# A change to a kernel

A Trainium2 kernel in raw Bass. Each change is traced through the code before it is run; then its result is given, and at the end why.

## The inputs

From the reference program:

~~~python
D_MODEL = 1024
BATCH = 1
SEQ = 1024
DEPTH = 1
DEC_BATCH = 1
DEC_SEQ = 1024
PAST_LEN = 128
N_HEADS_A = 8
HEAD_DIM_A = 64
DILATED_CONFIGS = ((128, 1), (512, 4), (2048, 16))
N_HEADS_B = 8
Q_LORA_RANK = 256
KV_LORA_RANK = 128
QK_NOPE_DIM = 64
QK_ROPE_DIM = 32
V_HEAD_DIM = 64
WIDTH_A = N_HEADS_A * HEAD_DIM_A
WIDTH_B = N_HEADS_B * V_HEAD_DIM
MIX_WIDTH = WIDTH_A + WIDTH_B
IN_PROJ_WIDTH = 3 * WIDTH_A + Q_LORA_RANK + KV_LORA_RANK + QK_ROPE_DIM
D_FF = 2816
CONV_WIDTH = 3
ROPE_THETA = 10000.0
EPS = 1e-6
Q_BLOCK = 128
NEG = -1e30
kernel_name = "hymba_dilated_mla_convffn_encoder"
_drawn_inputs = setup_inputs
def setup_inputs(seed: int = 0) -> dict:
    key = jax.random.key(seed)
    ks = jax.random.split(key, 20)
    f32 = jnp.float32
    def w(k, shape, fan_in):
        return jax.random.normal(k, shape, f32) * (fan_in ** -0.5)
    def gain(k, shape):
        return 1.0 + 0.1 * jax.random.normal(k, shape, f32)
    return {
        "x_prompt": jax.random.normal(ks[0], (BATCH, SEQ, D_MODEL), f32),
        "x_sample": jax.random.normal(ks[1], (DEC_BATCH, DEC_SEQ, D_MODEL), f32),
        "g_attn": gain(ks[2], (DEPTH, D_MODEL)),
        "w_in": w(ks[3], (DEPTH, D_MODEL, IN_PROJ_WIDTH), D_MODEL),
        "g_q_lora": gain(ks[4], (DEPTH, Q_LORA_RANK)),
        "w_uq": w(ks[5], (DEPTH, Q_LORA_RANK, N_HEADS_B * (QK_NOPE_DIM + QK_ROPE_DIM)), Q_LORA_RANK),
        "g_kv_lora": gain(ks[6], (DEPTH, KV_LORA_RANK)),
        "w_ukv": w(ks[7], (DEPTH, KV_LORA_RANK, N_HEADS_B * (QK_NOPE_DIM + V_HEAD_DIM)), KV_LORA_RANK),
        "g_out_a": gain(ks[8], (DEPTH, WIDTH_A)),
        "g_out_b": gain(ks[9], (DEPTH, WIDTH_B)),
        "w_o": w(ks[10], (DEPTH, MIX_WIDTH, D_MODEL), MIX_WIDTH),
        "g_ffn": gain(ks[11], (DEPTH, D_MODEL)),
        "w_up": w(ks[12], (DEPTH, D_MODEL, 2 * D_FF), D_MODEL),
        "w_conv": w(ks[13], (DEPTH, CONV_WIDTH, 2 * D_FF), CONV_WIDTH),
        "b_conv": 0.02 * jax.random.normal(ks[14], (DEPTH, 2 * D_FF), f32),
        "w_down": w(ks[15], (DEPTH, D_FF, D_MODEL), D_FF),
        "g_final": gain(ks[16], (D_MODEL,)),
    }
def setup_inputs(seed=0):
    import zlib
    import numpy as np
    out = dict(_drawn_inputs(seed))
    spreads = {}
    factors = {'b_conv': 5.052}
    for name, (base, spread) in spreads.items():
        noise = np.random.default_rng([zlib.crc32(name.encode()), seed]).standard_normal(out[name].shape)
        drawn = base * np.exp(spread * noise) if base else spread * noise
        out[name] = __import__('jax').numpy.asarray(drawn.astype(out[name].dtype))
    for name, factor in factors.items():
        out[name] = (out[name] * factor).astype(out[name].dtype)
    return out
~~~

## The kernel

This version passes the check below. Parts that the changes do not touch are left out, as marked.

~~~python
from contextlib import ExitStack
import concourse.bass as bass
from concourse import mybir
ALU = mybir.AluOpType
ACT = mybir.ActivationFunctionType
AXX = mybir.AxisListType.X
F32 = mybir.dt.float32
F32R = mybir.dt.float32r
BF16 = mybir.dt.bfloat16
P = 128
N_SEQ = 2
S = 1024
D = 1024
NT = S // P
NK = D // P
HEADS = 8
HA = 64
ROT = 32
HB = HA + ROT
WA = HEADS * HA
RQ, RKV = 256, 128
RC = RQ + RKV
F = 2816
NCH = F // (2 * P)
COL = 256
EPS = 1e-6
NEG_HUGE = -1e30
MASK_W = 2 * S - P
SCALE_A = float(HA) ** -0.5
SCALE_B = float(HB) ** -0.5
U_C, U_QK, U_V = 2, 4, 2
U_IN = U_C + U_QK + U_V
U_O = D // COL
U_ALL = U_IN + U_O
KV_COLS = RKV + ROT
EV_SEQ = (U_ALL - U_C) * NT
ROT_SEQ = (2 + U_QK) * NT
PHASES = 6
ENGINES = 4
LO_CREDIT = 2
EV_CREDIT = 4
YA_CREDIT = 2
def encoder_kernel(nc: bass.Bass, x_seqs, g_attn, w_in, g_q, w_uq, g_kv, w_ukv, g_out, w_o, g_ffn,
                   w_up, conv_wb, w_down, g_final, ident, stack_ident, cos_a, sin_a, cos_b, sin_b,
                   log_count, out):
    with ExitStack() as ctx:
        used = set()
        def place(name, shape, dt, offset_kb):
            return nc.alloc_sbuf_tensor_at(name, shape, dt, offset=BASE + int(offset_kb * 1024))
        def sem(name):
            return ctx.enter_context(nc.semaphore(name))
        BASE = 16512
        R_O, R_C, R_Q, R_X, R_REST = 3.5, 35.5, 67.5, 131.5, 195.5
        idn = place("idn", [P, P], F32, 0)
# ... lines 55 to 61 left out
        nm = place("nm", [P, 4], F32, 3.15625)
        den = place("den", [P, 2, NT], F32, 3.1875)
        rden = place("rden", [P, 4], F32, 3.25)
# ... lines 65 to 86 left out
        pt_hi = [place(f"pt_hi{i}", [P, NT, 2 * P], F32R, R_X + 16 * i) for i in range(2)]
        pt_lo = [place(f"pt_lo{i}", [P, NT, 2 * P], F32R, R_X + 16 * i + 8) for i in range(2)]
# ... lines 89 to 109 left out
        NUQ, NUKV = HEADS * HB, HEADS * 2 * HA
# ... lines 111 to 137 left out
        pair = [ctx.enter_context(nc.psum_tensor(f"pair{i}", [P, 2 * 512], F32)) for i in range(4)]
        def bank(i):
            return pair[i // 2][:, 512 * (i % 2):512 * (i % 2) + 512]
# ... lines 141 to 153 left out
        s_sc, s_max, s_nm, s_pr = sem("scores_ready"), sem("row_max"), sem("minus_max_ready"), sem("probs_ready")
        s_pt, s_pthi, s_ptlo = sem("probs_transposed"), sem("pt_hi_split"), sem("pt_lo_split")
        s_pv, s_ot, s_rden = sem("pv_ready"), sem("ot_evicted"), sem("rden_ready")
        s_mi, s_mihi, s_mid = sem("misc_bank_filled"), sem("misc_hi_split"), sem("misc_bank_free")
        s_vhi, s_vlo = sem("v_hi_split"), sem("v_lo_split")
# ... lines 159 to 167 left out
        def await_(eng, semaphore, value):
            eng.wait_ge(semaphore, value)
            eng.sem_inc(s_passed, 1)
        def begin(eng, s, ph):
            eng.wait_ge(s_phase, s * (PHASES * ENGINES) + ph * ENGINES)
        def end(eng):
            eng.drain().then_inc(s_phase, 1)
        ROUND = {0: 0, 1: 1, 3: 2, 5: 3}
        OSUM = {2: 0, 4: 1, 6: 2, 7: 3}
        @block.sync
        def _(sp):
            def begin_sp(s, ph):
                begin(sp, s, ph)
                sp.sem_inc(s_passed, 1)
# ... lines 182 to 191 left out
            with sp.Fori(0, N_SEQ) as s:
# ... lines 193 to 211 left out
                def stage(h, src, dst, width, n):
                    if n == "v":
                        sp.dma_start(dst[n][:], src[:, :, bass.ds(h * width, width)]).then_inc(s_st[n], 16)
                        return
                    for i in range(2):
                        if width == HA:
                            to, t = dst[n][:, :, i * HA:(i + 1) * HA], slice(0, NT)
                        else:
                            t = slice(i * NT // 2, (i + 1) * NT // 2)
                            to = dst[n][:, t, :]
                        sp.dma_start(to, src[:, t, bass.ds(h * width, width)]).then_inc(s_st[n], 16)
                def attention(mixer, src_q, src_k, src_v, dst, width):
                    pr0 = s * HEADS + mixer * (HEADS // 2)
                    srcs = dict(q=(src_q, width), k=(src_k, width), v=(src_v, HA))
                    for n in "qkv":
                        stage(0, srcs[n][0], dst, srcs[n][1], n)
                    await_(sp, s_mi, pr0 * 16 + 2)
                    stage(1, srcs["q"][0], dst, srcs["q"][1], "q")
                    await_(sp, s_mi, pr0 * 16 + 4)
                    stage(1, srcs["k"][0], dst, srcs["k"][1], "k")
                    await_(sp, s_vlo, pr0 * 2 + 1)
                    stage(1, srcs["v"][0], dst, srcs["v"][1], "v")
                    with sp.Fori(0, HEADS // 2 - 1) as j:
                        for e in range(2):
                            h2 = j * 2 + e + 2
                            await_(sp, s_mi, (pr0 + j) * 16 + 4 + 8 * e + 2)
                            stage(h2, srcs["q"][0], dst, srcs["q"][1], "q")
                            await_(sp, s_vlo, (pr0 + j) * 2 + e + 2)
                            stage(h2, srcs["v"][0], dst, srcs["v"][1], "v")
                            await_(sp, s_mi, (pr0 + j) * 16 + 4 + 8 * e + 6)
                            stage(h2, srcs["k"][0], dst, srcs["k"][1], "k")
# ... lines 243 to 263 left out
                def slot_free(u):
                    await_(sp, s_ulo, s * (6 * NCH) + u - 2)
                def load_up(b, c, slot):
                    col = (b % 2) * F + (b // 2) * P
                    sp.dma_start(ust[slot][:].rearrange("p (k n) -> p k n", k=NK),
                                 w_up_v[:, :, bass.ds(c * (2 * P) + col, P)]).then_inc(s_ust[slot], 16)
                def load_taps(b, c):
                    sp.dma_start(cw[b][:], conv_wb[:, bass.ds(c * 16 + 4 * b, 4)]).then_inc(s_cw[b], 16)
                def load_down(f, c, slot):
                    sp.dma_start(ust[slot][:], w_down[bass.ds(c * (2 * P) + f * P, P), :]).then_inc(s_ust[slot], 16)
# ... lines 274 to 298 left out
        def _(pe):
            def product(dst, passes):
                n = len(passes)
                for i, (lhs, rhs) in enumerate(passes):
                    mm = pe.matmul(dst, lhs, rhs, start=(i == 0), stop=(i == n - 1))
                return mm
            def transpose_tile(src, dst):
                for k in range(NK):
                    tr = pe.transpose(dst[:, k * P:(k + 1) * P], src[:, k * P:(k + 1) * P], idn[:])
                tr.then_inc(s_tr, 1)
            def unit(t, whi, wlo, n, dst):
                tok = slice(t * P, (t + 1) * P)
                passes = []
                for k in range(NK):
                    passes += [(at_hi[:, k, tok], whi[:, k, 0:n]), (at_hi[:, k, tok], wlo[:, k, 0:n]),
                               (at_lo[:, k, tok], whi[:, k, 0:n])]
                product(dst[:, 0:n], passes).then_inc(s_mm, 1)
            pe.wait_ge(s_const, 16 * 4)
            with pe.Fori(0, N_SEQ) as s:
# ... lines 318 to 347 left out
                def attention(mixer, prep_q, prep_k, score_passes, v2, ot, prob, st):
                    pr0 = s * HEADS + mixer * (HEADS // 2)
                    def scores(e, t):
                        q = slice(t * P, (t + 1) * P)
                        for half in range(2):
                            k = slice(half * 512, half * 512 + 512)
                            mm = product(pair[t % 2][:, k], score_passes(e, q, k))
                        mm.then_inc(s_sc, 1)
                    def round_(r, pr, m, heads_staged):
                        pe.wait_ge(s_mid, pr * 16 + m)
                        if r % 2 == 0:
                            pe.wait_ge(s_st["q" if r < 2 else "k"], heads_staged * 32)
                        (prep_q if r < 2 else prep_k)(r % 2)
                    def pv(e, g, pr):
                        i = 8 * e + 2 * g + 1
                        pe.wait_ge(s_ptlo, pr * 32 + 2 * i + 2 + LO_CREDIT)
                        if g == 0:
                            pe.wait_ge(s_vlo, pr * 2 + e + 1)
                        pe.wait_ge(s_ot, pr * 8 + 4 * e + g)
                        passes = []
                        for k in range(NT):
                            passes += [(v2[e][:, k, :], pt_hi[g % 2][:, k, :]), (v2[e][:, k, :], pt_lo[g % 2][:, k, :])]
                        product(bank(6)[:, 0:2 * P], passes).then_inc(s_pv, 1)
                    def osum(e, g, pr, m):
                        pe.wait_ge(s_ot, pr * 8 + 4 * e + g + 1)
                        pe.wait_ge(s_mid, pr * 16 + m)
                        for i in range(2):
                            mm = pe.matmul(bank(7)[:, i * HA:(i + 1) * HA], ot[:, i * P:(i + 1) * P], stk[:],
                                           start=True, stop=True)
                        mm.then_inc(s_mi, 1)
                    def head(e, pr, last):
                        m0 = 4 + 8 * e
                        for t in range(NT):
                            i = 8 * e + t
                            pe.wait_ge(s_pr, pr * 16 + i + 1)
                            for hb in range(2):
                                pe.wait_ge(s_ptlo, pr * 32 + 2 * i + hb - 1 + LO_CREDIT)
                                for k in range(4):
                                    c = (4 * hb + k) * P
                                    tr = pe.transpose(bank(4 + hb)[:, k * P:(k + 1) * P], prob[t % 2][:, c:c + P], idn[:])
                                tr.then_inc(s_pt, 1)
                            if t + 2 < NT:
                                scores(e, t + 2)
                            elif not last:
                                if t + 2 == NT:
                                    pe.wait_ge(s_mid, pr * 16 + m0 + 6)
                                scores(1 - e, t + 2 - NT)
                            if t in ROUND and not last:
                                round_(ROUND[t], pr, m0 + t, pr * 2 + e + 2)
                            if t % 2 == 1:
                                pv(e, t // 2, pr)
                            if t in OSUM:
                                m = m0 + (OSUM[t] if last else t)
                                osum(e, OSUM[t], pr, m)
                    def heads(pr, last):
                        head(0, pr, False)
                        head(1, pr, last)
                    for r in range(4):
                        round_(r, pr0, r, pr0 * 2 + 1)
                    pe.wait_ge(s_mid, pr0 * 16 + 4)
                    scores(0, 0)
                    scores(0, 1)
                    with pe.Fori(0, HEADS // 2 - 1) as j:
                        heads(pr0 + j, False)
                    heads(pr0 + (HEADS // 2 - 1), True)
                def prep(dst_rows, src):
                    def go(half):
                        for i in range(4):
                            tr = pe.transpose(bank(7)[0:dst_rows, i * P:(i + 1) * P], src[:, 4 * half + i, :], idn[:])
                        tr.then_inc(s_mi, 1)
                    return go
                begin(pe, s, 1)
# ... lines 420 to 449 left out
                def mlp_input(t):
                    pe.wait_ge(s_xn, s * (4 * NT) + 2 * NT + t + 1)
                    if t >= 2:
                        pe.wait_ge(s_alo, s * (3 * NT) + 2 * NT + t - 1)
                    transpose_tile(xn[t % 2], pair[2 + t % 2])
# ... lines 455 to 472 left out
                def up(b, c, first):
                    K = (s * NCH + c) * 4 + b
# ... lines 475 to 514 left out
        def _(act):
            def squares(src, n_cols, junk_buf, col, done, j0=0):
                act.activation(junk_buf[:, j0:j0 + n_cols], src, ACT.Square, accum_out=ss[:, col:col + 1]).then_inc(done, 1)
            def rms(col, n, n_cols, done, inc=True):
                op = act.activation(sd[:, col:col + n], ss[:, col:col + n], ACT.Sqrt, bias=eps[:, 0:1], scale=1.0 / n_cols)
                if inc:
                    op.then_inc(done, 1)
            def act_hi(t, src, idx):
                act.wait_ge(s_tr, idx + 1)
                act.copy(at_hi[:, :, t * P:(t + 1) * P], src[:].rearrange("p (k n) -> p k n", k=NK)).then_inc(s_ahi, 1)
            act.wait_ge(s_eps, 1)
            act.wait_ge(s_const, 16 * 4)
            with act.Fori(0, N_SEQ) as s:
# ... lines 528 to 530 left out
                def stats(t):
                    act.wait_ge(s_x[t % 2], s * (16 * NT // 2) + 16 * (t // 2 + 1))
                    squares(xt[t % 2][:], D, junk, 2 * t, s_ss)
                    act.wait_ge(s_ss, xb + t + 1)
                    rms(2 * t, 1, D, s_std)
                def w_split(u, src, dst):
                    act.wait_ge(s_wst, (s * U_ALL + u + 1) * 16)
                    act.copy(dst, src).then_inc(s_whi, 1)
# ... lines 539 to 573 left out
                def attention(mixer, hi_q, hi_k, v2, ot, prob, st, scale):
                    pr0 = s * HEADS + mixer * (HEADS // 2)
                    def prob_tile(e, t, pr):
                        i = 8 * e + t
                        act.wait_ge(s_nm, pr * 16 + i + 1)
                        act.activation(prob[t % 2][:], pair[t % 2][:], ACT.Exp, bias=nm[:, t % 4:t % 4 + 1],
                                       scale=scale, accum_out=den[:, e % 2, t:t + 1]).then_inc(s_pr, 1)
                    def round_(r, pr, m, e):
                        act.wait_ge(s_mi, pr * 16 + m + 1)
                        (hi_q if r < 2 else hi_k)(e, r % 2)
                    def v_split(e, heads_staged):
                        act.wait_ge(s_st["v"], heads_staged * 16)
                        act.copy(v2[e][:, :, 0:HA], st["v"][:]).then_inc(s_vhi, 1)
                    def head(e, pr, last):
                        m0 = 4 + 8 * e
                        for t in range(NT):
                            i = 8 * e + t
                            for hb in range(2):
                                act.wait_ge(s_pt, pr * 32 + 2 * i + hb + 1)
                                act.copy(pt_hi[t // 2 % 2][:, 4 * hb:4 * hb + 4, t % 2 * P:(t % 2 + 1) * P],
                                         bank(4 + hb).rearrange("p (k n) -> p k n", k=4)).then_inc(s_pthi, 1)
                            if t + 1 < NT:
                                prob_tile(e, t + 1, pr)
                            elif not last:
                                prob_tile(1, 0, pr) if e == 0 else prob_tile_next(pr)
                            if t in ROUND and not last:
                                round_(ROUND[t], pr, m0 + t, 1 - e)
                                if t == 0:
                                    v_split(1 - e, pr * 2 + e + 2)
                            if t % 2 == 1:
                                act.wait_ge(s_pv, pr * 8 + 4 * e + t // 2 + 1)
                                act.copy(ot[:], bank(6)[:, 0:2 * P]).then_inc(s_ot, 1)
                    def prob_tile_next(pr):
                        act.wait_ge(s_nm, pr * 16 + 17)
                        act.activation(prob[0][:], pair[0][:], ACT.Exp, bias=nm[:, 0:1],
                                       scale=scale, accum_out=den[:, 0, 0:1]).then_inc(s_pr, 1)
                    for r in range(4):
                        round_(r, pr0, r, 0)
                    v_split(0, pr0 * 2 + 1)
                    prob_tile(0, 0, pr0)
                    with act.Fori(0, HEADS // 2 - 1) as j:
                        head(0, pr0 + j, False)
                        head(1, pr0 + j, False)
                    head(0, pr0 + (HEADS // 2 - 1), False)
                    head(1, pr0 + (HEADS // 2 - 1), True)
                def hi_of(dst, rows):
                    def go(e, half):
                        act.copy(dst[e][0:rows, half * 512:half * 512 + 512], bank(7)[0:rows, :]).then_inc(s_mihi, 1)
                    return go
                begin(act, s, 1)
# ... lines 624 to 641 left out
                def o_stats(t):
                    act.activation(junk2[:, 0:WA], o[:, t, 0:WA], ACT.Square, accum_out=ss[:, 2 * t:2 * t + 1])
                    act.activation(junk2[:, WA:D], o[:, t, WA:D], ACT.Square, accum_out=ss[:, 2 * t + 1:2 * t + 2]).then_inc(s_ss, 1)
                    act.wait_ge(s_ss, xb + NT + t + 1)
                    rms(2 * t, 2, WA, s_std)
# ... lines 647 to 657 left out
                def x1_stats(t, base):
                    squares(x1[:, t, :], D, junk2 if base == 2 * NT else junk3, 2 * t, s_ss)
                    act.wait_ge(s_ss, xb + base + t + 1)
                    rms(2 * t, 1, D, s_std)
# ... lines 662 to 669 left out
                def split(u3, slot, dst):
                    act.wait_ge(s_ust[slot], (s * (2 * NCH) + u3) * 16)
                    act.copy(dst, ust[slot][:]).then_inc(s_uhi, 1)
                def split_up(b, c_next, u3, slot):
                    split(u3, slot, wu_hi[b][:].rearrange("p k n -> p (k n)"))
                def conv(b, c):
                    K = (s * NCH + c) * 4 + b
# ... lines 677 to 684 left out
                def silu(f, c):
                    act.wait_ge(s_cv, (s * NCH + c) * 4 + 2 * f + 1)
                    act.activation(cg[:], cg[:], ACT.Silu).then_inc(s_sg, 1)
                def hidden_hi(f, c):
                    act.wait_ge(s_h, (s * NCH + c) * 2 + f + 1)
                    act.copy(h_hi[f][:], cv[:]).then_inc(s_hhi, 1)
                def chunk(c, first, last):
                    def next_up(b, k):
                        if not last:
                            split_up(b, c + 1, c * 2 + (4 + k) // 3 + 1, (4 + k) % 3)
# ... lines 695 to 722 left out
        def _(dve):
# ... lines 724 to 732 left out
            def act_lo(t, src, idx):
                dve.wait_ge(s_ahi, idx + 1)
                tok = slice(t * P, (t + 1) * P)
                dve.tensor_tensor(at_lo[:, :, tok], src[:].rearrange("p (k n) -> p k n", k=NK),
                                  at_hi[:, :, tok].bitcast(F32), ALU.subtract).then_inc(s_alo, 1)
# ... lines 738 to 750 left out
            with dve.Fori(0, N_SEQ) as s:
# ... lines 752 to 754 left out
                def w_split(u, src, hi, lo):
                    dve.wait_ge(s_whi, s * U_ALL + u + 1)
                    dve.tensor_tensor(lo, src, hi.bitcast(F32), ALU.subtract).then_inc(s_wlo, 1)
                def xnorm(t):
                    normalise(xt[t % 2][:], xt[t % 2][:], gin[:], 2 * t, xb + t)
# ... lines 760 to 795 left out
                for u in range(U_V):
                    for t in range(NT):
                        dve.wait_ge(s_mm, s * (U_ALL * NT) + (U_C + U_QK + u) * NT + t + 1)
                        dve.tensor_copy(va[:, t, u * COL:(u + 1) * COL], bank(t % 4)[:, 0:COL]).then_inc(s_evd, 1)
                end(dve)
                def attention(mixer, lo_q, lo_k, v2, st, scale):
                    pr0 = s * HEADS + mixer * (HEADS // 2)
                    def row_max(t, idx):
                        m, n = mx[:, t % 4:t % 4 + 1], nm[:, t % 4:t % 4 + 1]
                        sc = pair[t % 2][:]
                        if mixer == 0:
                            await_(dve, s_sc, idx + 1)
                            u0 = (NT - 1 - t) * P
                            dve.tensor_tensor_reduce(sc, sc, logc[:, u0:u0 + S], 1.0, -3e38, ALU.add, ALU.max, m).then_inc(s_max, 1)
                        else:
                            dve.wait_ge(s_sc, idx + 1)
                            dve.tensor_reduce(m, sc, AXX, ALU.max).then_inc(s_max, 1)
                        dve.wait_ge(s_max, idx + 1)
                        dve.tensor_scalar(n, m, -scale, None, ALU.mult).then_inc(s_nm, 1)
                    def round_(r, m, e, idx):
                        dve.wait_ge(s_mihi, idx + 1)
                        (lo_q if r < 2 else lo_k)(e, r % 2)
                    def v_split(e, idx):
                        dve.wait_ge(s_vhi, idx + 1)
                        dve.tensor_tensor(v2[e][:, :, HA:P], st["v"][:], v2[e][:, :, 0:HA].bitcast(F32), ALU.subtract).then_inc(s_vlo, 1)
                    def head(e, pr, h, last):
                        m0 = 4 + 8 * e
                        for t in range(NT):
                            i = 8 * e + t
                            for hb in range(2):
                                dve.wait_ge(s_pthi, pr * 32 + 2 * i + hb + 1)
                                dst = (slice(None), slice(4 * hb, 4 * hb + 4), slice(t % 2 * P, (t % 2 + 1) * P))
                                dve.tensor_tensor(pt_lo[t // 2 % 2][dst], bank(4 + hb).rearrange("p (k n) -> p k n", k=4),
                                                  pt_hi[t // 2 % 2][dst].bitcast(F32), ALU.subtract).then_inc(s_ptlo, 1)
                            if t in ROUND and not last:
                                round_(ROUND[t], m0 + t, 1 - e, pr * 8 + 4 + 4 * e + ROUND[t])
                                if t == 0:
                                    v_split(1 - e, pr * 2 + e + 1)
                            if t in OSUM:
                                g = OSUM[t]
                                m = m0 + (g if last else t)
                                gi = pr * 8 + 4 * e + g
                                r2 = slice(g % 2 * 2, g % 2 * 2 + 2)
                                dve.wait_ge(s_mi, pr * 16 + m + 1)
                                dve.reciprocal(rden[:, r2], den[:, e, 2 * g:2 * g + 2]).then_inc(s_rden, 1)
                                dve.wait_ge(s_rden, gi + 1)
                                dve.tensor_tensor(o[:, 2 * g:2 * g + 2, bass.ds(h, HA)],
                                                  bank(7)[:, 0:2 * HA].rearrange("p (i x) -> p i x", i=2),
                                                  rden[:, r2].unsqueeze(2).to_broadcast([P, 2, HA]), ALU.mult).then_inc(s_mid, 1)
                            if t + 2 < NT or not last:
                                row_max((t + 2) % NT, pr * 16 + i + 2)
                    for r in range(4):
                        round_(r, r, 0, pr0 * 8 + r)
                    v_split(0, pr0 * 2)
                    row_max(0, pr0 * 16)
                    row_max(1, pr0 * 16 + 1)
                    with dve.Fori(0, HEADS // 2 - 1) as j:
                        for e in range(2):
                            head(e, pr0 + j, j * (2 * HA) + (mixer * WA + e * HA), False)
                    for e in range(2):
                        head(e, pr0 + (HEADS // 2 - 1), mixer * WA + (HEADS - 2 + e) * HA, e == 1)
                def lo_of(dst, hi, r0, r1):
                    def go(e, half):
                        c = slice(half * 512, half * 512 + 512)
                        dve.tensor_tensor(dst[e][r0:r1, c], bank(7)[r0:r1, :], hi[e][r0:r1, c].bitcast(F32),
                                          ALU.subtract).then_inc(s_mid, 1)
                    return go
                begin(dve, s, 1)
# ... lines 864 to 885 left out
                def onorm(t):
                    if t >= 2:
                        dve.wait_ge(s_tr, tb + NT + t - 1)
                    normalise(xn[t % 2], o[:, t, :], gout, 2 * t, xb + NT + t, halves=2)
# ... lines 890 to 898 left out
                def xnorm2(t):
                    dve.wait_ge(s_tr, tb + (2 * NT + t - 1 if t >= 2 else 2 * NT))
                    normalise(xn[t % 2], x1[:, t, :], gffn, 2 * t, xb + 2 * NT + t)
# ... lines 902 to 916 left out
                def split(u, slot, hi, lo):
                    dve.wait_ge(s_uhi, s * (6 * NCH) + u + 1)
                    dve.tensor_tensor(lo, ust[slot][:], hi.bitcast(F32), ALU.subtract).then_inc(s_ulo, 1)
                def split_up(b, u, slot):
                    split(u, slot, wu_hi[b][:].rearrange("p k n -> p (k n)"), wu_lo[b][:].rearrange("p k n -> p (k n)"))
                def conv(b, c):
                    K = (s * NCH + c) * 4 + b
                    buf, u = (cg if b % 2 == 0 else cv), pair[b % 2]
                    dve.wait_ge(s_ci, K + 1)
                    dve.scalar_tensor_tensor(buf[:, 1:S], u[:, 0:S - 1], cw[b][:, 0:1], buf[:, 1:S], ALU.mult, ALU.add).then_inc(s_c0, 1)
                    dve.wait_ge(s_c0, K + 1)
                    dve.scalar_tensor_tensor(buf[:, 0:S - 1], u[:, 1:S], cw[b][:, 2:3], buf[:, 0:S - 1], ALU.mult, ALU.add).then_inc(s_cv, 1)
                def hidden(f, c):
                    i = (s * NCH + c) * 2 + f
                    dve.wait_ge(s_sg, i + 1)
                    dve.wait_ge(s_cv, (s * NCH + c) * 4 + 2 * f + 2)
                    dve.tensor_tensor(cv[:], cg[:], cv[:], ALU.mult).then_inc(s_h, 1)
                    dve.wait_ge(s_hhi, i + 1)
                    dve.tensor_tensor(h_lo[f][:], cv[:], h_hi[f][:].bitcast(F32), ALU.subtract).then_inc(s_hlo, 1)
                def add_down(t, c):
                    dve.wait_ge(s_dn, (s * NCH + c) * NT + t + 1)
                    dve.tensor_tensor(x1[:, t, :], pair[2 + t % 2][:], x1[:, t, :], ALU.add).then_inc(s_ya, 1)
                def chunk(c, first, last):
                    def next_up(b, k):
                        if not last:
                            split_up(b, c * 6 + 4 + k, (4 + k) % 3)
# ... lines 943 to 973 left out
    def rotary(width):
        half = width // 2
        inv = (np.float32(10000.0) ** (-np.arange(half, dtype=np.float32) * np.float32(2.0 / width))).astype(np.float32)
        ang = np.arange(S, dtype=np.float32)[:, None] * inv[None, :]
        cos, sin = np.cos(ang).astype(np.float32), np.sin(ang).astype(np.float32)
        per_tile = lambda a: np.ascontiguousarray(a.reshape(NT, P, width).transpose(1, 0, 2))
        return per_tile(np.concatenate([cos, cos], 1)), per_tile(np.concatenate([-sin, sin], 1))
# ... lines 981 to 989 left out
def kernel(x_prompt, x_sample, g_attn, w_in, g_q_lora, w_uq, g_kv_lora, w_ukv, g_out_a, g_out_b, w_o,
# ... lines 991 to 1006 left out
    for name, v in arrays.items():
        arrays[name] = v = a(v)
        args[name] = nc.dram_tensor(f"in_{name}", v.shape, mybir.dt.from_np(v.dtype), kind="ExternalInput").ap()
    args["out"] = nc.dram_tensor("out_y", (N_SEQ * S, D), F32, kind="ExternalOutput").ap()
# ... lines 1011 to 1015 left out
~~~

## The check

Each version is built for the chip and then run in the instruction-level simulator with its race detector on. The run must end, and the outputs must be finite and agree with the reference within bounds. A version can fail by a data race, a semaphore race, a deadlock, NaN or inf, wrong values, a read of memory that it has not written, or a refusal by the build. The simulator fills memory that was never written with NaN and refuses most reads of bytes that still belong to an earlier tile.

## Change 1, to the kernel above

~~~diff
--- before.py
+++ after.py
@@ -172,8 +172,23 @@
             eng.wait_ge(s_phase, s * (PHASES * ENGINES) + ph * ENGINES)
         def end(eng):
             eng.drain().then_inc(s_phase, 1)
-        ROUND = {0: 0, 1: 1, 3: 2, 5: 3}
-        OSUM = {2: 0, 4: 1, 6: 2, 7: 3}
+        BODY = [(0, 3, "round", 2), (0, 4, "osum", 0), (0, 5, "round", 3), (0, 6, "osum", 1),
+                (0, 7, "round", 0), (1, 0, "osum", 2), (1, 1, "round", 1), (1, 2, "osum", 3)]
+        FIRST = 6
+        def steps(n, left):
+            m = n * 8 + (FIRST if left else FIRST - 2)
+            for off, t, use, a in BODY:
+                if (use == "round" and left < (2 if a < 2 else 1)) or (off and not left):
+                    if not off:
+                        yield off, t, None, a, None
+                    elif left:
+                        yield off, t, None, a, None
+                    elif use == "osum":
+                        yield off, t, use, a, m
+                        m = m + 1
+                else:
+                    yield off, t, use, a, m
+                    m = m + 1
         @block.sync
         def _(sp):
             def begin_sp(s, ph):
@@ -221,25 +236,24 @@
                             to = dst[n][:, t, :]
                         sp.dma_start(to, src[:, t, bass.ds(h * width, width)]).then_inc(s_st[n], 16)
                 def attention(mixer, src_q, src_k, src_v, dst, width):
-                    pr0 = s * HEADS + mixer * (HEADS // 2)
+                    n0 = s * (2 * HEADS) + mixer * HEADS
                     srcs = dict(q=(src_q, width), k=(src_k, width), v=(src_v, HA))
                     for n in "qkv":
                         stage(0, srcs[n][0], dst, srcs[n][1], n)
-                    await_(sp, s_mi, pr0 * 16 + 2)
+                    await_(sp, s_mi, n0 * 8 + 2)
                     stage(1, srcs["q"][0], dst, srcs["q"][1], "q")
-                    await_(sp, s_mi, pr0 * 16 + 4)
+                    await_(sp, s_mi, n0 * 8 + 4)
                     stage(1, srcs["k"][0], dst, srcs["k"][1], "k")
-                    await_(sp, s_vlo, pr0 * 2 + 1)
+                    await_(sp, s_vlo, n0 + 1)
                     stage(1, srcs["v"][0], dst, srcs["v"][1], "v")
-                    with sp.Fori(0, HEADS // 2 - 1) as j:
-                        for e in range(2):
-                            h2 = j * 2 + e + 2
-                            await_(sp, s_mi, (pr0 + j) * 16 + 4 + 8 * e + 2)
-                            stage(h2, srcs["q"][0], dst, srcs["q"][1], "q")
-                            await_(sp, s_vlo, (pr0 + j) * 2 + e + 2)
-                            stage(h2, srcs["v"][0], dst, srcs["v"][1], "v")
-                            await_(sp, s_mi, (pr0 + j) * 16 + 4 + 8 * e + 6)
-                            stage(h2, srcs["k"][0], dst, srcs["k"][1], "k")
+                    with sp.Fori(0, HEADS - 2) as h:
+                        n = n0 + h
+                        await_(sp, s_mi, n * 8 + (FIRST - 1))
+                        stage(h + 2, srcs["q"][0], dst, srcs["q"][1], "q")
+                        await_(sp, s_vlo, n + 2)
+                        stage(h + 2, srcs["v"][0], dst, srcs["v"][1], "v")
+                        await_(sp, s_mi, n * 8 + (FIRST + 3))
+                        stage(h + 2, srcs["k"][0], dst, srcs["k"][1], "k")
                 begin_sp(s, 1)
                 sp.dma_start(logc[:], log_count).then_inc(s_logc, 16)
                 attention(0, qk, qk[:, :, WA:2 * WA], va, st_a, HA)
@@ -346,70 +360,85 @@
                             unit(t, w_hi[e], w_lo[e], COL, bank(t % 4))
                 end(pe)
                 def attention(mixer, prep_q, prep_k, score_passes, v2, ot, prob, st):
-                    pr0 = s * HEADS + mixer * (HEADS // 2)
+                    n0 = s * (2 * HEADS) + mixer * HEADS
                     def scores(e, t):
                         q = slice(t * P, (t + 1) * P)
                         for half in range(2):
                             k = slice(half * 512, half * 512 + 512)
                             mm = product(pair[t % 2][:, k], score_passes(e, q, k))
                         mm.then_inc(s_sc, 1)
-                    def round_(r, pr, m, heads_staged):
-                        pe.wait_ge(s_mid, pr * 16 + m)
+                    def round_(r, m, heads_staged):
+                        pe.wait_ge(s_mid, m)
                         if r % 2 == 0:
                             pe.wait_ge(s_st["q" if r < 2 else "k"], heads_staged * 32)
                         (prep_q if r < 2 else prep_k)(r % 2)
-                    def pv(e, g, pr):
-                        i = 8 * e + 2 * g + 1
-                        pe.wait_ge(s_ptlo, pr * 32 + 2 * i + 2 + LO_CREDIT)
-                        if g == 0:
-                            pe.wait_ge(s_vlo, pr * 2 + e + 1)
-                        pe.wait_ge(s_ot, pr * 8 + 4 * e + g)
-                        passes = []
-                        for k in range(NT):
-                            passes += [(v2[e][:, k, :], pt_hi[g % 2][:, k, :]), (v2[e][:, k, :], pt_lo[g % 2][:, k, :])]
-                        product(bank(6)[:, 0:2 * P], passes).then_inc(s_pv, 1)
-                    def osum(e, g, pr, m):
-                        pe.wait_ge(s_ot, pr * 8 + 4 * e + g + 1)
-                        pe.wait_ge(s_mid, pr * 16 + m)
+                    def pv(e, n, g, half):
+                        if half != 1:
+                            pe.wait_ge(s_ptlo, n * 16 + 4 * g + 4 + LO_CREDIT)
+                            if g == 0:
+                                pe.wait_ge(s_vlo, n + 1)
+                            pe.wait_ge(s_ot, n * 4 + g)
+                        keys = range(NT) if half is None else range(half * NT // 2, (half + 1) * NT // 2)
+                        for k in keys:
+                            pe.matmul(bank(6)[:, 0:2 * P], v2[e][:, k, :], pt_hi[g % 2][:, k, :],
+                                      start=(k == 0), stop=False)
+                            mm = pe.matmul(bank(6)[:, 0:2 * P], v2[e][:, k, :], pt_lo[g % 2][:, k, :],
+                                           start=False, stop=(k == NT - 1))
+                        if half != 0:
+                            mm.then_inc(s_pv, 1)
+                    def osum(n, g, m):
+                        pe.wait_ge(s_ot, n * 4 + g + 1)
+                        pe.wait_ge(s_mid, m)
                         for i in range(2):
                             mm = pe.matmul(bank(7)[:, i * HA:(i + 1) * HA], ot[:, i * P:(i + 1) * P], stk[:],
                                            start=True, stop=True)
                         mm.then_inc(s_mi, 1)
-                    def head(e, pr, last):
-                        m0 = 4 + 8 * e
-                        for t in range(NT):
-                            i = 8 * e + t
-                            pe.wait_ge(s_pr, pr * 16 + i + 1)
-                            for hb in range(2):
-                                pe.wait_ge(s_ptlo, pr * 32 + 2 * i + hb - 1 + LO_CREDIT)
-                                for k in range(4):
-                                    c = (4 * hb + k) * P
-                                    tr = pe.transpose(bank(4 + hb)[:, k * P:(k + 1) * P], prob[t % 2][:, c:c + P], idn[:])
-                                tr.then_inc(s_pt, 1)
-                            if t + 2 < NT:
-                                scores(e, t + 2)
-                            elif not last:
-                                if t + 2 == NT:
-                                    pe.wait_ge(s_mid, pr * 16 + m0 + 6)
-                                scores(1 - e, t + 2 - NT)
-                            if t in ROUND and not last:
-                                round_(ROUND[t], pr, m0 + t, pr * 2 + e + 2)
-                            if t % 2 == 1:
-                                pv(e, t // 2, pr)
-                            if t in OSUM:
-                                m = m0 + (OSUM[t] if last else t)
-                                osum(e, OSUM[t], pr, m)
-                    def heads(pr, last):
-                        head(0, pr, False)
-                        head(1, pr, last)
+                    def step(e, n, t, left):
+                        pe.wait_ge(s_pr, n * 8 + t + 1)
+                        if t + 2 < NT:
+                            scores(e, t + 2)
+                        elif left:
+                            if t + 2 == NT:
+                                pe.wait_ge(s_mid, n * 8 + (FIRST + 3))
+                            scores(1 - e, t + 2 - NT)
+                        for hb in range(2):
+                            pe.wait_ge(s_ptlo, n * 16 + 2 * t + hb - 1 + LO_CREDIT)
+                            for k in range(4):
+                                c = (4 * hb + k) * P
+                                tr = pe.transpose(bank(4 + hb)[:, k * P:(k + 1) * P], prob[t % 2][:, c:c + P], idn[:])
+                            tr.then_inc(s_pt, 1)
+                    def body(e, n, left):
+                        for off, t, use, a, m in steps(n, left):
+                            if use == "round":
+                                round_(a, m, n + (2 if a >= 2 else 3))
+                            if not (off and not left):
+                                step((e + off) % 2, n + off, t, left - off)
+                            if use == "osum":
+                                osum(n, a, m)
+                            if off == 0:
+                                pv(e, n, t // 2 - 1, t % 2)
+                            elif t < 2 and left:
+                                pv(e, n, 3, t)
+                            elif t < 2:
+                                pv(e, n, 3, None)
+                            elif left:
+                                pv(1 - e, n + 1, 0, 0)
                     for r in range(4):
-                        round_(r, pr0, r, pr0 * 2 + 1)
-                    pe.wait_ge(s_mid, pr0 * 16 + 4)
+                        round_(r, n0 * 8 + r, n0 + 1)
+                    pe.wait_ge(s_mid, n0 * 8 + 4)
                     scores(0, 0)
                     scores(0, 1)
+                    round_(0, n0 * 8 + 4, n0 + 2)
+                    step(0, n0, 0, HEADS - 1)
+                    round_(1, n0 * 8 + 5, n0 + 2)
+                    step(0, n0, 1, HEADS - 1)
+                    step(0, n0, 2, HEADS - 1)
+                    pv(0, n0, 0, 0)
                     with pe.Fori(0, HEADS // 2 - 1) as j:
-                        heads(pr0 + j, False)
-                    heads(pr0 + (HEADS // 2 - 1), True)
+                        for e in range(2):
+                            body(e, j * 2 + (n0 + e), 2)
+                    body(0, n0 + (HEADS - 2), 1)
+                    body(1, n0 + (HEADS - 1), 0)
                 def prep(dst_rows, src):
                     def go(half):
                         for i in range(4):
@@ -572,50 +601,54 @@
                         w_split(j * 2 + 4 + e, wst[:], w_hi[e][:])
                 end(act)
                 def attention(mixer, hi_q, hi_k, v2, ot, prob, st, scale):
-                    pr0 = s * HEADS + mixer * (HEADS // 2)
-                    def prob_tile(e, t, pr):
-                        i = 8 * e + t
-                        act.wait_ge(s_nm, pr * 16 + i + 1)
+                    n0 = s * (2 * HEADS) + mixer * HEADS
+                    def prob_tile(e, n, t):
+                        act.wait_ge(s_nm, n * 8 + t + 1)
                         act.activation(prob[t % 2][:], pair[t % 2][:], ACT.Exp, bias=nm[:, t % 4:t % 4 + 1],
-                                       scale=scale, accum_out=den[:, e % 2, t:t + 1]).then_inc(s_pr, 1)
-                    def round_(r, pr, m, e):
-                        act.wait_ge(s_mi, pr * 16 + m + 1)
+                                       scale=scale, accum_out=den[:, e, t:t + 1]).then_inc(s_pr, 1)
+                    def round_(r, m, e):
+                        act.wait_ge(s_mi, m + 1)
                         (hi_q if r < 2 else hi_k)(e, r % 2)
                     def v_split(e, heads_staged):
                         act.wait_ge(s_st["v"], heads_staged * 16)
                         act.copy(v2[e][:, :, 0:HA], st["v"][:]).then_inc(s_vhi, 1)
-                    def head(e, pr, last):
-                        m0 = 4 + 8 * e
-                        for t in range(NT):
-                            i = 8 * e + t
-                            for hb in range(2):
-                                act.wait_ge(s_pt, pr * 32 + 2 * i + hb + 1)
-                                act.copy(pt_hi[t // 2 % 2][:, 4 * hb:4 * hb + 4, t % 2 * P:(t % 2 + 1) * P],
-                                         bank(4 + hb).rearrange("p (k n) -> p k n", k=4)).then_inc(s_pthi, 1)
-                            if t + 1 < NT:
-                                prob_tile(e, t + 1, pr)
-                            elif not last:
-                                prob_tile(1, 0, pr) if e == 0 else prob_tile_next(pr)
-                            if t in ROUND and not last:
-                                round_(ROUND[t], pr, m0 + t, 1 - e)
-                                if t == 0:
-                                    v_split(1 - e, pr * 2 + e + 2)
-                            if t % 2 == 1:
-                                act.wait_ge(s_pv, pr * 8 + 4 * e + t // 2 + 1)
-                                act.copy(ot[:], bank(6)[:, 0:2 * P]).then_inc(s_ot, 1)
-                    def prob_tile_next(pr):
-                        act.wait_ge(s_nm, pr * 16 + 17)
-                        act.activation(prob[0][:], pair[0][:], ACT.Exp, bias=nm[:, 0:1],
-                                       scale=scale, accum_out=den[:, 0, 0:1]).then_inc(s_pr, 1)
+                    def evict(n, g):
+                        act.wait_ge(s_pv, n * 4 + g + 1)
+                        act.copy(ot[:], bank(6)[:, 0:2 * P]).then_inc(s_ot, 1)
+                    def step(e, n, t, left):
+                        if t + 1 < NT:
+                            prob_tile(e, n, t + 1)
+                        elif left:
+                            prob_tile(1 - e, n + 1, 0)
+                        for hb in range(2):
+                            act.wait_ge(s_pt, n * 16 + 2 * t + hb + 1)
+                            act.copy(pt_hi[t // 2 % 2][:, 4 * hb:4 * hb + 4, t % 2 * P:(t % 2 + 1) * P],
+                                     bank(4 + hb).rearrange("p (k n) -> p k n", k=4)).then_inc(s_pthi, 1)
+                    def body(e, n, left):
+                        for off, t, use, a, m in steps(n, left):
+                            if use == "osum":
+                                evict(n, a)
+                            if use == "round":
+                                round_(a, m, 1 - e if a >= 2 else e)
+                            if not (off and not left):
+                                step((e + off) % 2, n + off, t, left - off)
+                            if off and t == 2 and left > 1:
+                                v_split(e, n + 3)
                     for r in range(4):
-                        round_(r, pr0, r, 0)
-                    v_split(0, pr0 * 2 + 1)
-                    prob_tile(0, 0, pr0)
+                        round_(r, n0 * 8 + r, 0)
+                    v_split(0, n0 + 1)
+                    prob_tile(0, n0, 0)
+                    round_(0, n0 * 8 + 4, 1)
+                    step(0, n0, 0, HEADS - 1)
+                    round_(1, n0 * 8 + 5, 1)
+                    step(0, n0, 1, HEADS - 1)
+                    step(0, n0, 2, HEADS - 1)
+                    v_split(1, n0 + 2)
                     with act.Fori(0, HEADS // 2 - 1) as j:
-                        head(0, pr0 + j, False)
-                        head(1, pr0 + j, False)
-                    head(0, pr0 + (HEADS // 2 - 1), False)
-                    head(1, pr0 + (HEADS // 2 - 1), True)
+                        for e in range(2):
+                            body(e, j * 2 + (n0 + e), 2)
+                    body(0, n0 + (HEADS - 2), 1)
+                    body(1, n0 + (HEADS - 1), 0)
                 def hi_of(dst, rows):
                     def go(e, half):
                         act.copy(dst[e][0:rows, half * 512:half * 512 + 512], bank(7)[0:rows, :]).then_inc(s_mihi, 1)
@@ -799,7 +832,7 @@
                         dve.tensor_copy(va[:, t, u * COL:(u + 1) * COL], bank(t % 4)[:, 0:COL]).then_inc(s_evd, 1)
                 end(dve)
                 def attention(mixer, lo_q, lo_k, v2, st, scale):
-                    pr0 = s * HEADS + mixer * (HEADS // 2)
+                    n0 = s * (2 * HEADS) + mixer * HEADS
                     def row_max(t, idx):
                         m, n = mx[:, t % 4:t % 4 + 1], nm[:, t % 4:t % 4 + 1]
                         sc = pair[t % 2][:]
@@ -812,48 +845,54 @@
                             dve.tensor_reduce(m, sc, AXX, ALU.max).then_inc(s_max, 1)
                         dve.wait_ge(s_max, idx + 1)
                         dve.tensor_scalar(n, m, -scale, None, ALU.mult).then_inc(s_nm, 1)
-                    def round_(r, m, e, idx):
+                    def round_(r, e, idx):
                         dve.wait_ge(s_mihi, idx + 1)
                         (lo_q if r < 2 else lo_k)(e, r % 2)
                     def v_split(e, idx):
                         dve.wait_ge(s_vhi, idx + 1)
                         dve.tensor_tensor(v2[e][:, :, HA:P], st["v"][:], v2[e][:, :, 0:HA].bitcast(F32), ALU.subtract).then_inc(s_vlo, 1)
-                    def head(e, pr, h, last):
-                        m0 = 4 + 8 * e
-                        for t in range(NT):
-                            i = 8 * e + t
-                            for hb in range(2):
-                                dve.wait_ge(s_pthi, pr * 32 + 2 * i + hb + 1)
-                                dst = (slice(None), slice(4 * hb, 4 * hb + 4), slice(t % 2 * P, (t % 2 + 1) * P))
-                                dve.tensor_tensor(pt_lo[t // 2 % 2][dst], bank(4 + hb).rearrange("p (k n) -> p k n", k=4),
-                                                  pt_hi[t // 2 % 2][dst].bitcast(F32), ALU.subtract).then_inc(s_ptlo, 1)
-                            if t in ROUND and not last:
-                                round_(ROUND[t], m0 + t, 1 - e, pr * 8 + 4 + 4 * e + ROUND[t])
-                                if t == 0:
-                                    v_split(1 - e, pr * 2 + e + 1)
-                            if t in OSUM:
-                                g = OSUM[t]
-                                m = m0 + (g if last else t)
-                                gi = pr * 8 + 4 * e + g
-                                r2 = slice(g % 2 * 2, g % 2 * 2 + 2)
-                                dve.wait_ge(s_mi, pr * 16 + m + 1)
-                                dve.reciprocal(rden[:, r2], den[:, e, 2 * g:2 * g + 2]).then_inc(s_rden, 1)
-                                dve.wait_ge(s_rden, gi + 1)
-                                dve.tensor_tensor(o[:, 2 * g:2 * g + 2, bass.ds(h, HA)],
-                                                  bank(7)[:, 0:2 * HA].rearrange("p (i x) -> p i x", i=2),
-                                                  rden[:, r2].unsqueeze(2).to_broadcast([P, 2, HA]), ALU.mult).then_inc(s_mid, 1)
-                            if t + 2 < NT or not last:
-                                row_max((t + 2) % NT, pr * 16 + i + 2)
+                    def osum(e, n, g, col, m):
+                        r2 = slice(g % 2 * 2, g % 2 * 2 + 2)
+                        dve.wait_ge(s_mi, m + 1)
+                        dve.reciprocal(rden[:, r2], den[:, e, 2 * g:2 * g + 2]).then_inc(s_rden, 1)
+                        dve.wait_ge(s_rden, n * 4 + g + 1)
+                        dve.tensor_tensor(o[:, 2 * g:2 * g + 2, bass.ds(col, HA)],
+                                          bank(7)[:, 0:2 * HA].rearrange("p (i x) -> p i x", i=2),
+                                          rden[:, r2].unsqueeze(2).to_broadcast([P, 2, HA]), ALU.mult).then_inc(s_mid, 1)
+                    def step(n, t, left):
+                        if t + 2 < NT or left:
+                            row_max((t + 2) % NT, n * 8 + t + 2)
+                        for hb in range(2):
+                            dve.wait_ge(s_pthi, n * 16 + 2 * t + hb + 1)
+                            dst = (slice(None), slice(4 * hb, 4 * hb + 4), slice(t % 2 * P, (t % 2 + 1) * P))
+                            dve.tensor_tensor(pt_lo[t // 2 % 2][dst], bank(4 + hb).rearrange("p (k n) -> p k n", k=4),
+                                              pt_hi[t // 2 % 2][dst].bitcast(F32), ALU.subtract).then_inc(s_ptlo, 1)
+                    def body(e, n, col, left):
+                        for off, t, use, a, m in steps(n, left):
+                            if use == "round":
+                                round_(a, 1 - e if a >= 2 else e, n * 4 + {2: 6, 3: 7, 0: 8, 1: 9}[a])
+                            if not (off and not left):
+                                step(n + off, t, left - off)
+                            if use == "osum":
+                                osum(e, n, a, col, m)
+                            if off and t == 2 and left > 1:
+                                v_split(e, n + 2)
                     for r in range(4):
-                        round_(r, r, 0, pr0 * 8 + r)
-                    v_split(0, pr0 * 2)
-                    row_max(0, pr0 * 16)
-                    row_max(1, pr0 * 16 + 1)
+                        round_(r, 0, n0 * 4 + r)
+                    v_split(0, n0)
+                    row_max(0, n0 * 8)
+                    row_max(1, n0 * 8 + 1)
+                    round_(0, 1, n0 * 4 + 4)
+                    step(n0, 0, HEADS - 1)
+                    round_(1, 1, n0 * 4 + 5)
+                    step(n0, 1, HEADS - 1)
+                    step(n0, 2, HEADS - 1)
+                    v_split(1, n0 + 1)
                     with dve.Fori(0, HEADS // 2 - 1) as j:
                         for e in range(2):
-                            head(e, pr0 + j, j * (2 * HA) + (mixer * WA + e * HA), False)
-                    for e in range(2):
-                        head(e, pr0 + (HEADS // 2 - 1), mixer * WA + (HEADS - 2 + e) * HA, e == 1)
+                            body(e, j * 2 + (n0 + e), j * (2 * HA) + (mixer * WA + e * HA), 2)
+                    body(0, n0 + (HEADS - 2), mixer * WA + (HEADS - 2) * HA, 1)
+                    body(1, n0 + (HEADS - 1), mixer * WA + (HEADS - 1) * HA, 0)
                 def lo_of(dst, hi, r0, r1):
                     def go(e, half):
                         c = slice(half * 512, half * 512 + 512)
~~~

### Trace

1. The hunks, in order.
- Hunk 1: `ROUND`/`OSUM` give way to `BODY`, `FIRST = 6` and the generator `steps(n, left)`, which numbers the uses `m` of bank 7.
- Hunk 2 (SP): per-head loop, new thresholds on `s_mi` before restaging q and k.
- Hunk 3 (PE): scores precede the transposes; `pv` is split into halves on bank 6; round, step, osum, pv per `BODY` entry; longer prologue.
- Hunk 4 (ACT): `prob_tile(t+1)` precedes the `pt_hi` copies; `evict` moves before the step; `v_split` moves.
- Hunks 5 and 6 (DVE): `row_max(t+2)` precedes the `pt_lo` subtracts; `osum` follows the step; new `s_mihi` indices.

2. Numbering of `m`, with n0 = 0. Prologue: rounds m = 0..5. Body n with left 2: m = 8n+6 (k round 2), +7 (osum 0), +8 (round 3), +9 (osum 1), +10 (q round 0), +11 (osum 2), +12 (round 1), +13 (osum 3). Body 6 (left 1) starts at 54, skips rounds 0 and 1, ends at 59. Body 7 starts at 56+4 = 60, four osums, ends at 63. Total 64 = 8·8, so the next mixer's `n0 * 8` lines up. `s_mihi`: 6 + 6·4 + 2 = 32, and index `n*4+6` continues from prologue index 5.

3. SP thresholds. q of head h+2 needs `s_mi` ≥ 8n+5. For n = 0 the q rounds of head 1 are m = 4 and m = 5, and the second completes at count 6. Does the DMA at count 5 overwrite staging that `round_(1, n0*8+5, …)` still reads? `prep` reads `src[:, 4 * half + i, :]`, so half 1 reads tiles 4..7 of the q staging. `stage` for q writes all NT tiles (width HA) or both halves (width HB). Count 5 means only m = 4 has finished. The old code waited for 4+2 = 6, after rounds m = 4 and 5. The new threshold is one short, subject to the other SP waits.

4. Other waits before that DMA: `s_mi` ≥ 4 and `await_(sp, s_vlo, n0 + 1)` in the prologue. `s_vlo` = 1 comes from DVE `v_split(0, n0)`, before any row_max. Neither covers m = 5. On PE, m = 5 comes after `step(0, n0, 0, …)`, which waits on `s_pr` ≥ 1 and on `s_mid` ≥ 5, well after `s_mi` = 5. So the DMA of head 2's q is unordered against the transposes that read head 1's q tiles 4..7. How `prep_q` binds to the staging buffer lies in left-out lines; the printed `prep` and the old threshold show that the round reads it.

5. Later trips of the same wait. Head n+2's staging must follow head n+1's q rounds, which run in body n−1 at m = 8(n−1)+10 and +12 = 8n+2 and 8n+4. Completion of 8n+4 gives count 8n+5, which matches `FIRST - 1`. So for n ≥ 1 the threshold is exact; only n = 0 differs, because the prologue puts those rounds at m = 4 and 5. For k: head n+1's rounds are m = 8n+6, 8n+8, done at count 8n+9 = `FIRST + 3`, exact for every n. For v: `s_vlo` ≥ n+2 follows the DVE read of head n+1, itself behind `s_vhi`.

6. Could a deadlock stop the run before the race? PE reaches `s_mi` = 5 through rounds 0..3, `scores(0,0)`, `scores(0,1)`, then `round_(0, 4, 2)`: `s_mid` ≥ 4 and `s_st["q"]` ≥ 64, given by SP after `s_mi` ≥ 2. It completes. ACT: `prob_tile(0,0,0)` after `s_nm` ≥ 1, round m = 4, then step 0 with `prob_tile(1)` on `s_nm` ≥ 2, both from DVE's first row_max calls. PE step 0: `s_pr` ≥ 1, scores 2, transposes. DVE: round m = 4 gives `s_mid` = 5, row_max(2), `pt_lo`. PE round m = 5 then runs. The racing pair is therefore reached.

7. Earlier hazards in step 0 and 1. `scores(0,2)` writes `pair[0]` after `s_pr` ≥ 1, the Exp that read it. ACT `prob_tile(t+1)` writes `prob[(t+1)%2]`, last read by the transposes of step t−1; ACT waited `s_pt` for those in its step t−1, which closes it. In ACT step 1, `prob_tile(2)` overwrites `prob[0]` after `s_pt` ≥ 2. `nm` and `mx` rotate over four columns: row_max(t+2) follows `s_sc`, which follows `s_pr` ≥ t+1, so column (t+2)%4 was consumed.

8. Semaphore `s_st["q"]`. The head 2 DMAs start at count 5, after PE passed its wait for 64 ahead of m = 4. The increments are ordered behind that wait, so no second reading of 64 arises. The Trainium skill, DMA: Bandwidth & Descriptors, states that DMA engines wait on no semaphore and only the issuing sequencer's wait holds a transfer back; here that wait is the one found short.

9. `pt_hi`/`pt_lo` and bank 6. `pv(e,n,0,0)` after step 2 waits `s_ptlo` ≥ 4 + credit (tiles 0, 1). Its second half runs after step 3's transposes. `pt_hi[0]` is rewritten by ACT in step 4 after `s_pt` for step 4's transposes, which are issued after those matmuls; the Trainium skill, TensorE: Matmul & The Clock Gate, states that matmuls start and finish in program order. Between the halves only banks 0–5 and 7 are written, so the open group in bank 6 keeps its bits. `evict(n,0)` at entry t = 4 waits `s_pv` ≥ 4n+1, given at the end of entry t = 3. `pv(g=1, half 0)` waits `s_ot` ≥ 4n+1. `ot` rewrite: `evict(n,1)` follows `s_pv` of a pv issued after `osum(n,0)`.

10. `den` and `v2`. DVE `osum(3)` reads `den[:, e, 6:8]` in the next head's step 2, which writes `den[:, 1-e]`; no overlap. ACT `v_split(e, n+3)` rewrites `v2[e]` after step (1,2)'s `s_pt` wait, behind `pv(e,n,3,1)` on PE. In body 7, entry (0,7) yields step 7, entry (1,0) yields osum 2 and `pv(e,n,3,None)`, entry (1,1) yields nothing, entry (1,2) osum 3. In body 6, entry (1,1) yields `None` and runs `pv(e,n,3,1)`. Counts come to four `s_pv` per head.

11. Scores of the next head at t = 6 wait `s_mid` ≥ 8n+9, the `lo_k` of round 3 (m = 8n+8). Its q rounds finished earlier in the same count.

12. Weighing. Counts balance and no cycle appears on the way to the prologue's end. The fault that stands is the first trip of the SP loop: `await_(sp, s_mi, n * 8 + (FIRST - 1))` passes at 5, while the transposes of m = 5 still have to read the q staging. Nothing orders the DMA write against that read on any schedule, and it is met in mixer 0 of the first sequence. The forecast is a data race on the q staging buffer, ahead of the wrong values it would cause.

Verdict before the run: it fails with a data race (chance of passing: 4 in 100).

### Result

The version failed with a data race.

~~~text
RaceCondition: Single-core race (core 0)
READ(stqa_102) without proper synchronization with prior op WRITE(stqa_102) that updates head_q_staged to 80, but this READ only waited on head_q_staged >= 64. The prior op is SDMA packets on HWDGE queue of SP (qSPDynamicHW) engines 0,1,2,3,4,5,6,7,8,9,10,11,12,13,14,15 (#36 on engine 0).
Prior Instruction I-351 :  SP DMACopy out=[dt.float32@stqa_102_set:[[1024, 128], [128, 8], [1, 64]]] in=[dt.float32@qk_76_set:R[SP_tmp_349][[8192, 128], [1024, 8], [1, 64]]] queue=qSPDynamicHW mode=Copy oob_is_err=True cce_op=AluOpType.bypass single_packet=False ant_dge_precooked=False  update:S[head_q_staged]+=16
Current Instruction I-1854 :  PE Matmult wait:S[misc_bank_free]>=R[PE_tmp_1851] out=[dt.float32@pair3_set+512:[[1024, 128], [1, 128]]] in=[dt.float32@idn_49_set:[[128, 128], [1, 128]], dt.float32@stqa_102_set+512:[[1024, 128], [1, 128]]] start_tensor_calc=True stop_tensor_calc=True is_transpose=True tile_size=(128, 128) tile_position=(0, 0) 
~~~

## Trying a fix

Steps 3 to 5 found it: WRITE(stqa_102) raising head_q_staged to 80 is head 2's first q DMA, and I-1854 at +512 is tile 4, the opening transpose of m = 5. Before the first trip, SP must see `s_mi` reach `n0 * 8 + 6`; later trips are exact.

~~~diff
--- before.py
+++ after.py
@@ -243,5 +243,5 @@
                     await_(sp, s_mi, n0 * 8 + 2)
                     stage(1, srcs["q"][0], dst, srcs["q"][1], "q")
-                    await_(sp, s_mi, n0 * 8 + 4)
+                    await_(sp, s_mi, n0 * 8 + 6)
                     stage(1, srcs["k"][0], dst, srcs["k"][1], "k")
                     await_(sp, s_vlo, n0 + 1)
~~~

SP now passes both q rounds of head 1 before it stages head 1's k and v, and so before head 2's q. Neither round needs that k or v: k is first needed at m = 6 and v after step 2, so no cycle arises. The number of `await_` calls, and with it the total of `s_passed`, stays the same. The risk left is a second fault in the reordered steps that this race hid; the recounted orders of banks, `ot` and `v2` show none. Chance of passing: 85 in 100.

The patched version passed the check.

The run confirms that the fault is gone and that the later count raises no deadlock in the simulator; the patched version was not run on a chip. The patch cures the fault with more order than needed: head 1's k and v are now also staged only after m = 5, giving up their overlap with step 0. A separate wait for `n0 * 8 + 6` after the v staging, just before the loop, would spare them; no run tested that.

## Why change 1 failed

The rule comes from the code: a restage must wait for both rounds that read the buffer. Before the change the prologue rounds of the first head and the pair loop's rounds had their own thresholds, and the loop's `4 + 8 * e + 2` counted both q rounds at every trip.

A chip is exposed too (not run): by the Trainium skill's page DMA: Bandwidth & Descriptors, only the issuing sequencer's wait holds a DMA back, so head 2's q can replace head 1's tiles 4..7.

The trace in hindsight. Step 3 decided it: m = 5 completes at count 6 while the wait asks for 5. Step 5, counting with n0 = 0, correctly confined the shortfall to the first trip; in general that is n = n0, once in each mixer of each sequence. Step 6 showed that the pair is reached.

One slip, in step 4: "`step(0, n0, 0, …)`, which waits on `s_pr` ≥ 1 and on `s_mid` ≥ 5". That step has no `s_mid` wait at t = 0; `pe.wait_ge(s_mid, m)` stands in `round_`, where the message shows it on the transpose.

Step 4 left the binding of `prep_q` to the staging buffer to left-out lines; the message settles it, since the transpose reads `stqa_102`. The patched version changes only SP's wait, and its pass bears out that the balance of counts in step 2 and the bank and `ot` orders in step 9 hold.

To carry over. When a software pipeline is re-skewed and its prologue is written by hand, evaluate each buffer-reuse threshold of the loop at the first trip against the prologue's own counts, since the last reader may sit at a different count there than in the steady state.
